# A change to a kernel

A Trainium2 kernel in Tile. Each change is traced through the code before it is run; then its result is given, and at the end why.

## The inputs

From the reference program:

~~~python
D_MODEL = 1024
BATCH = 1
SEQ = 256
DEPTH = 1
D_FF = 2816
A_HEADS = 8
A_HEAD_DIM = 64
A_WIDTH = A_HEADS * A_HEAD_DIM
MOBA_BLOCK = 256
MOBA_TOPK = 3
Q_CHUNK = 64
G_GROUPS = 8
G_CHUNK = 128
G_WIDTH = 512
G_GROUP_DIM = G_WIDTH // G_GROUPS
IN_WIDTH = 3 * A_WIDTH + 2 * G_WIDTH
N_BRANCHES = 2
EPS = 1e-6
kernel_name = "hybrid_moba_gmlp_macaron_block"
_drawn_inputs = setup_inputs
def setup_inputs(seed: int = 0) -> dict:
    key = jax.random.key(seed)
    ks = jax.random.split(key, 24)
    L, D = DEPTH, D_MODEL
    def w(k, shape, fan_in, mult=1.0):
        return jax.random.normal(k, shape, jnp.float32) * (mult * fan_in ** -0.5)
    def gain(k, shape):
        return 1.0 + 0.05 * jax.random.normal(k, shape, jnp.float32)
    def bias(k, shape, s=0.02):
        return s * jax.random.normal(k, shape, jnp.float32)
    return {
        "x": jax.random.normal(ks[0], (BATCH, SEQ, D), jnp.float32),
        "ffn1_norm": gain(ks[1], (L, D)),
        "ffn1_w_gate": w(ks[2], (L, D, D_FF), D),
        "ffn1_w_up": w(ks[3], (L, D, D_FF), D),
        "ffn1_w_down": w(ks[4], (L, D_FF, D), D_FF),
        "mix_norm": gain(ks[5], (L, D)),
        "w_in": w(ks[6], (L, D, IN_WIDTH), D),
        "gmlp_ln_g": gain(ks[7], (L, G_WIDTH)),
        "gmlp_ln_b": bias(ks[8], (L, G_WIDTH)),
        "gmlp_w_s": w(ks[9], (L, G_GROUPS, G_CHUNK, G_CHUNK), G_CHUNK, 0.5),
        "gmlp_b_s": 1.0 + bias(ks[10], (L, G_GROUPS, G_CHUNK), 0.05),
        "w_branch_attn": w(ks[11], (L, A_WIDTH, D), A_WIDTH),
        "w_branch_gmlp": w(ks[12], (L, G_WIDTH, D), G_WIDTH),
        "w_gate": w(ks[13], (L, D, N_BRANCHES * D), D),
        "b_gate": bias(ks[14], (L, N_BRANCHES * D)),
        "w_out": w(ks[15], (L, D, D), D),
        "ffn2_norm": gain(ks[16], (L, D)),
        "ffn2_w_gate": w(ks[17], (L, D, D_FF), D),
        "ffn2_w_up": w(ks[18], (L, D, D_FF), D),
        "ffn2_w_down": w(ks[19], (L, D_FF, D), D_FF),
        "final_norm": gain(ks[20], (D,)),
    }
def setup_inputs(seed=0):
    import zlib
    import numpy as np
    out = dict(_drawn_inputs(seed))
    spreads = {}
    factors = {'gmlp_ln_g': 8.0,
     'gmlp_ln_b': 34.678,
     'gmlp_b_s': 3.592,
     'b_gate': 8.0,
     'ffn2_norm': 3.061}
    for name, (base, spread) in spreads.items():
        noise = np.random.default_rng([zlib.crc32(name.encode()), seed]).standard_normal(out[name].shape)
        drawn = base * np.exp(spread * noise) if base else spread * noise
        out[name] = __import__('jax').numpy.asarray(drawn.astype(out[name].dtype))
    for name, factor in factors.items():
        out[name] = (out[name] * factor).astype(out[name].dtype)
    return out
~~~

## The kernel

This version passes the check below.

~~~python
from contextlib import ExitStack
import numpy as np
import concourse.bass as bass
import concourse.tile as tile
from concourse import mybir
from concourse._compat import with_exitstack
from concourse.masks import make_identity
F32 = mybir.dt.float32
F32R = mybir.dt.float32r
BF16 = mybir.dt.bfloat16
AF = mybir.ActivationFunctionType
ALU = mybir.AluOpType
AX = mybir.AxisListType
PSUM = bass.MemoryType.PSUM
P = 128
D = 1024
S = 256
NT = S // P
DFF = 2816
KB = D // P
FB = DFF // P
HEADS = 8
HD = 64
AW = HEADS * HD
GG = 8
GW = 512
EPS = 1e-6
UC = 256
CH = 256
NC = DFF // CH
FIRST = 2
RING = 5
RAW = 7
DEEP = RING - 1
ALONE = RING - 2
PAIRED = RING - 3
SEVEN = (0, 2, 4, 6)
REST = [k for k in range(FB) if k // 2 not in SEVEN]
PLAIN = len(REST) // 2
WARM = 17
@with_exitstack
def block_kernel(ctx, tc, t, out):
    nc = tc.nc
    consts = ctx.enter_context(tc.tile_pool(name="consts", bufs=1))
    rawp = ctx.enter_context(tc.tile_pool(name="rawp", bufs=RAW))
    sump = ctx.enter_context(tc.tile_pool(name="sump", bufs=2))
    wp = ctx.enter_context(tc.tile_pool(name="wp", bufs=RING))
    act = ctx.enter_context(tc.tile_pool(name="act", bufs=1))
    tmp = ctx.enter_context(tc.tile_pool(name="tmp", bufs=2))
    small = ctx.enter_context(tc.tile_pool(name="small", bufs=4))
    psum = ctx.enter_context(tc.tile_pool(name="psum", bufs=8, space=PSUM))
    dram = ctx.enter_context(tc.tile_pool(name="dram", bufs=1, space=bass.MemoryType.DRAM))
    def bank(name):
        return psum.tile([P, 512], F32, tag="ps", name=name)
    def by_32(x):
        return x.rearrange("p (q t) -> p q t", t=32)
    def h_block(c):
        return h[:, c // 4, :, c % 4 * 32:(c % 4 + 1) * 32]
    ROW = S + 2 * CH
    front = act.tile([P, 2 * FB * S], F32, tag="aT", name="front")
    def load_front(queue, k, end, c0=0, c1=ROW):
        a, b = KB * (k + c0 > 0) + k * ROW + c0, KB + (end - 1) * ROW + c1
        queue.dma_start(front[:, a:b], t["first"][:, a:b])
    load_front(nc.sync, 0, 1, 0, S + CH)
    load_front(nc.scalar, 0, 1, S + CH, ROW)
    load_front(nc.sync, 1, 2)
    ident = consts.tile([P, P], F32, name="ident")
    make_identity(nc, ident)
    nhalf = consts.tile([P, 1], F32, name="nhalf")
    nc.vector.memset(nhalf, -0.5)
    eps = consts.tile([P, 1], F32, name="eps")
    nc.vector.memset(eps, EPS)
    ones = consts.tile([P, P], F32R, name="ones")
    nc.scalar.activation(ones, ident, AF.Identity, scale=0.0, bias=1.0)
    warm = small.tile([P, 1], F32, tag="warm", name="warm", bufs=1)
    nc.scalar.activation(warm, nhalf, AF.Silu)
    zeros = act.tile([P, S], BF16, tag="ws", name="zeros")
    nc.vector.memset(zeros, 0.0)
    wps = bank("warm")
    for i in range(WARM):
        nc.tensor.matmul(wps[:, :S], zeros[:, :P], zeros, start=True, stop=True)
    units = []
    def add_units(name, n):
        first = len(units)
        units.extend((name, i) for i in range(n))
        return first
    f1 = add_units("f1", 2 * NC)
    f1d = []
    for n in range(PLAIN):
        if n < len(SEVEN):
            f1d.append((len(units), n))
            units.extend([("f1s", n, "single"), ("f1s", n, "sums")])
        f1d.append((len(units), None))
        units.append(("f1d", n))
    mq, mk, mgv = (len(units) + i for i in range(3))
    units.extend((name, i) for i in range(2) for name in ("q", "k", "gv"))
    mu, mv = (add_units(name, 2) for name in ("u", "v"))
    mg = add_units("gate", 8)
    mb = len(units)
    units.extend([("bg", 0), ("ba", 0), ("bg", 1), ("ba", 1)])
    mo = add_units("out", 4)
    f2 = add_units("f2", 2 * NC)
    f2d = []
    for i in range(FB // 2):
        f2d.append(len(units))
        units.extend([("f2d", i, "single"), ("f2d", i, "sums")] if i in SEVEN else [("f2d", i)])
    def kind(i):
        return units[i][2] if len(units[i]) > 2 else None
    parts, raws = {}, {}
    fetched, done_to = [2 * FIRST], [2 * FIRST]
    hold = [None]
    def unit_tile(i):
        a, b = t[units[i][0]].shape[2:]
        shape = {"single": [P, 3, 2, 512], "sums": [P, 4, 2, 512]}.get(kind(i), [P, a, 2, b])
        parts[i] = wp.tile(shape, F32R, tag="w", name=f"w{i}")
    def half(i, hf):
        a = t[units[i][0]].shape[2]
        return slice(hf * a // 2, (hf + 1) * a // 2)
    def fetch_to(n):
        while fetched[0] < min(n, hold[0] or n, 2 * len(units)):
            i, hf = divmod(fetched[0], 2)
            fetched[0] += 1
            if kind(i) == "sums":
                continue
            name, u = units[i][:2]
            _, p, a, b = t[name].shape
            raws[i, hf] = rawp.tile([P, a // 2, b], F32, tag="raw", name=f"raw{i}_{hf}")
            nc.sync.dma_start(raws[i, hf], t[name][u][:, half(i, hf), :])
    def split_half(later=False):
        i, hf = divmod(done_to[0], 2)
        if hf == 0:
            unit_tile(i)
        fetch_to(done_to[0] + RAW)
        done_to[0] += 1
        if kind(i):
            return quarters(i, hf)
        w, sl = parts[i], half(i, hf)
        return split(w[:, sl, 0, :], w[:, sl, 1, :], raws.pop((i, hf)), later)
    def quarters(i, hf):
        w = parts[i]
        if kind(i) == "single":
            r = raws[i, hf].rearrange("p one (n c) -> p (one n) c", c=512)
            r, to = (r, w[:, 1:3]) if hf else (r[:, :1], w[:, :1])
        else:
            if hf == 0:
                (a, b), (c, d) = ([r[:, 0, n:n + 512] for n in (0, 512)] for r in [raws.pop((i - 1, k)) for k in range(2)])
                for k in range(2):
                    raws[i, k] = sump.tile([P, 2, 512], F32, tag="sum", name=f"sum{i}_{k}")
                first, second = raws[i, 0], raws[i, 1]
                nc.vector.tensor_add(first[:, 0], a, b)
                nc.vector.tensor_add(first[:, 1], b, d)
                nc.vector.tensor_add(second[:, 0], first[:, 0], d)
                nc.vector.tensor_add(second[:, 1], second[:, 0], c)
            r, to = raws.pop((i, hf)), w[:, 2 * hf:2 * hf + 2]
        return split(to[:, :, 0, :], to[:, :, 1, :], r)
    def split_to(n):
        while done_to[0] < 2 * min(n, len(units)):
            split_half()
        fetch_to(done_to[0] + RAW)
    def unit(i, ahead=PAIRED):
        split_to(i + 1 + ahead)
        return parts[i]
    def mm_high(ps, st, both, first, last):
        nc.tensor.matmul(ps, st, both.rearrange("p two n -> p (two n)"), start=first, stop=last)
    def mm_low(ps, st, both):
        n = both.shape[-1]
        nc.tensor.matmul(ps[:, n:], st, both[:, 0, :], start=False, stop=False)
    def by_passes(sides, ks=range(KB), K=KB):
        for k in ks:
            if k < K - 1:
                for ps, of in sides:
                    (sh, _), both = of(k)
                    mm_high(ps, sh, both, k == 0, False)
        for k in ks:
            for ps, of in sides:
                (_, sl), both = of(k)
                mm_low(ps, sl, both)
        if K - 1 in ks:
            for ps, of in sides:
                (sh, _), both = of(K - 1)
                mm_high(ps, sh, both, False, True)
    def mm3(ps, st, mv_, first, last):
        (sh, sl), (mh, ml) = st, mv_
        nc.tensor.matmul(ps, sh, mh, start=first, stop=False)
        nc.tensor.matmul(ps, sh, ml, start=False, stop=False)
        nc.tensor.matmul(ps, sl, mh, start=False, stop=last)
    def split(hi, lo, src, later=False):
        nc.scalar.copy(hi, src)
        def rest():
            nc.vector.tensor_sub(lo, src, hi.bitcast(F32))
        return rest if later else rest()
    def alloc_T(name, tags):
        return [act.tile([P, 4, 2, S], F32R, tag=tag, name=f"{name}{c}") for c, tag in enumerate(tags)]
    def both_of(nT, k):
        return nT[k // 4][:, k % 4]
    def block_of(nT, k):
        return both_of(nT, k)[:, 0, :], both_of(nT, k)[:, 1, :]
    def in_order():
        return tc.manual_schedule(engines={mybir.EngineType.DVE, mybir.EngineType.Activation})
    squares = {}
    def square(two, pair, name, tag=None):
        if pair == 0:
            squares[name] = act.tile([P, KB, S], F32, tag=tag, name=f"sq{name}")
        to = squares[name][:, 2 * pair:2 * pair + 2, :]
        if len(two.shape) == 4:
            to = to.rearrange("p b (q t) -> p b q t", t=32)
        nc.scalar.activation(to, two, AF.Square, scale=D ** -0.5)
    def token_sums(name, engine=nc.vector):
        sq = squares[name]
        for n in (4, 2, 1):
            engine.tensor_add(sq[:, :n, :], sq[:, :n, :], sq[:, n:2 * n, :])
    def sum_parts(name):
        sq = squares[name]
        squares[name] = tmp.tile([P, 2, S], F32R, tag="hg", name=f"sqp{name}")
        split(squares[name][:, 0, :], squares[name][:, 1, :], sq[:, 0, :])
    def token_factors(name):
        ps = bank(f"sums{name}")
        nc.tensor.matmul(ps, ones, squares.pop(name).rearrange("p two n -> p (two n)"), start=True, stop=True)
        ms = small.tile([P, NT], F32, tag="ms", name=f"ms{name}")
        for j in range(NT):
            so_far = EPS
            for q in range(2):
                own = tmp.tile([P, P], BF16, tag="own", name=f"own{name}{j}{q}", bufs=1)
                to = ms[:, j:j + 1] if q else small.tile([P, 1], F32, tag="ms1", name=f"ms1{name}{j}")
                nc.vector.tensor_tensor_reduce(own, ps[:, q * S + j * P:q * S + (j + 1) * P], ident, 1.0, so_far,
                                               op0=ALU.mult, op1=ALU.add, accum_out=to)
                so_far = to
        r = small.tile([P, NT], F32, tag="rstd", name=f"rstd{name}")
        nc.gpsimd.tensor_tensor(r, ms, nhalf.to_broadcast([P, NT]), op=ALU.pow)
        return [r[:, j:j + 1] for j in range(NT)]
    HALVES = ((0, 512), (512, 512))
    def high_part(nT, c, gain):
        nc.scalar.activation(by_32(block_of(nT, c)[0]), h_block(c), AF.Identity, scale=gain[:, c:c + 1])
    def low_part(nT, c, gain):
        hi, low = block_of(nT, c)
        nc.vector.scalar_tensor_tensor(by_32(low), h_block(c), gain[:, c:c + 1], by_32(hi).bitcast(F32),
                                       op0=ALU.mult, op1=ALU.subtract)
    def down_features(i0, n_units, both_of_k, scale, gain, nT, name, free, near, behind):
        acc = [bank(f"acc{name}{c}") for c in range(KB)]
        K = 2 * n_units
        def blocks(cs, ks):
            def of(c):
                def at(k):
                    w, sl = parts[i0 + k // 2], slice(c * P, (c + 1) * P)
                    return (w[:, k % 2, 0, sl], w[:, k % 2, 1, sl]), both_of_k(k)
                return at
            by_passes([(acc[c], of(c)) for c in cs], ks, K)
        far = n_units - near
        for i in range(far):
            unit(i0 + i, ALONE if i == far - 1 else PAIRED)
            for cs in ((range(4), range(4, 6), range(6, KB)) if i == 0 else (range(KB),)):
                blocks(cs, (2 * i, 2 * i + 1))
            for then in behind[i:i + 1]:
                then()
        lows = []
        for c in range(KB):
            blocks([c], range(2 * far, K))
            for q in range(2):
                nc.vector.scalar_tensor_tensor(h_block(c), by_32(acc[c][:, q * S:(q + 1) * S]), scale, h_block(c),
                                               op0=ALU.mult, op1=ALU.add)
            high_part(nT, c, gain)
            if c:
                low_part(nT, c - 1, gain)
            if c in (4, KB - 1):
                lows.append(split_half(True))
            if c % 2:
                pair = h[:, c // 4, :, (c - 1) % 4 * 32:(c % 4 + 1) * 32]
                square(pair.rearrange("p q (b t) -> p b q t", t=32), c // 2, name, free)
        low_part(nT, KB - 1, gain)
        for rest in lows:
            rest()
        token_sums(name)
        sum_parts(name)
    def product(banks, name, key, st, w, last):
        first = key not in banks
        if first:
            banks[key] = bank(f"acc{name}" + "_".join(map(str, key)))
        mm3(banks[key], st, w, first, last)
    def seven(name, at, i, tokens_of, acc, shared, ahead=DEEP):
        a, b, d = tokens_of(2 * i, 0), tokens_of(2 * i + 1, 0), tokens_of(2 * i + 1, 1)
        last = i == SEVEN[-1]
        def of(w, n):
            return w[:, n, 0, :], w[:, n, 1, :]
        def form(n):
            return tuple(hidden.forms[i][:, n, two, :] for two in range(2))
        w = unit(at, ahead)
        product(shared, name, (1,), a, of(w, 0), last)
        product(acc, name, (0, 0), b, of(w, 1), False)
        product(acc, name, (0, 512), form(3), of(w, 2), False)
        w = unit(at + 1, ahead)
        product(shared, name, (5,), form(0), of(w, 0), last)
        product(shared, name, (7,), form(1), of(w, 1), last)
        product(shared, name, (6,), form(2), of(w, 2), last)
        product(acc, name, (1, 0), d, of(w, 3), False)
    def settle_seven(name, shared, scale, hh):
        p1, p5, p6, p7 = (shared[n,] for n in (1, 5, 6, 7))
        both = sump.tile([P, 2, 512], F32, tag="sum", name=f"both{name}")
        m, u = both[:, 0], both[:, 1]
        def add(x, by, j, c0):
            to = hh[:, j, c0:c0 + 512]
            nc.vector.scalar_tensor_tensor(to, x, by, to, op0=ALU.mult, op1=ALU.add)
        nc.scalar.copy(u, p1)
        add(p1, scale, 0, 0)
        nc.vector.tensor_add(u, p6, u)
        nc.vector.tensor_add(m, p7, u)
        add(m, scale, 1, 0)
        def rest():
            nc.vector.tensor_add(u, p5, u)
            add(u, -scale, 0, 512)
            nc.vector.tensor_add(m, p5, m)
            add(m, -scale, 1, 512)
        return rest
    def down(at, part_of, scale, hh, name, done, cuts, behind):
        acc, shared = {}, {}
        K = 2 * len(at)
        near = K - 4
        def add(ps, j, c0, n):
            sl = slice(c0, c0 + n)
            nc.vector.scalar_tensor_tensor(hh[:, j, sl], ps, scale, hh[:, j, sl], op0=ALU.mult, op1=ALU.add)
        def tokens_of(k, j):
            return tuple(p[:, j * P:(j + 1) * P] for p in part_of(k))
        def ends(j, c0, k):
            return k == (K - 1 if (c0, 512) in cuts[j] else near - 1)
        for i in range(len(at) - 2):
            if i in SEVEN:
                seven(name, at[i], i, tokens_of, acc, shared)
                if i == SEVEN[-1]:
                    settle_seven(name, shared, scale, hh)()
            else:
                w = unit(at[i], DEEP)
                for kk in range(2):
                    for j in range(NT):
                        for c0, n in HALVES:
                            product(acc, name, (j, c0), tokens_of(2 * i + kk, j),
                                    tuple(w[:, kk, two, c0:c0 + n] for two in range(2)), ends(j, c0, 2 * i + kk))
            for then in behind[i:i + 1]:
                then()
        for j in range(NT):
            for c0, n in HALVES:
                if (c0, n) not in cuts[j]:
                    add(acc[j, c0], j, c0, n)
        for j in range(NT):
            for hf, (c0, n) in enumerate(cuts[j]):
                whole = (c0, n) in HALVES
                ps = acc[j, c0] if whole else bank(f"end{name}{j}{c0}")[:, :n]
                for i in range(len(at) - 2, len(at)):
                    for kk in range(2):
                        k = 2 * i + kk
                        w = unit(at[i])
                        mm3(ps, tokens_of(k, j), tuple(w[:, kk, two, c0:c0 + n] for two in range(2)),
                            not whole and k == near, k == K - 1)
                add(ps, j, c0, n)
                done(hh, j, hf)
    def chunk(i0, nT, name, c, us=range(2), ps=None, apart=1, ahead=ALONE):
        if ps is None:
            ps = [bank(f"{name}_{c}{j}") for j in range(NT)]
        for u in us:
            w = unit(i0 + 2 * c + apart * u, ahead)
            for k in range(4):
                for j in range(NT):
                    st = tuple(p[:, j * P:(j + 1) * P] for p in block_of(nT, 4 * u + k))
                    mm3(ps[j], st, (w[:, k, 0, :], w[:, k, 1, :]), u + k == 0, u == 1 and k == 3)
        return ps
    def from_way(to, way):
        squares32 = way.rearrange("(q r) a n -> r q a n", r=32)
        for a in range(4):
            nc.sync.dma_start(to[32 * a:32 * a + 32], squares32[:, :, a, :])
    def by_token(way):
        return way.rearrange("(j p) a n -> p j (a n)", p=P)
    def settle_in(to, back):
        to = to.rearrange("p k two (q c) -> p two q k c", c=32)
        split(to[:, 0], to[:, 1], back.rearrange("p q (k c) -> p q k c", c=32))
    class Hidden:
        def __init__(self, name):
            self.name = name
            self.aT = act.tile([P, FB, 2, S], F32R, tag="aT", name=f"{name}h")
            self.turned, self.way, self.back, self.forms = {}, {}, {}, {}
        def glu(self, c, ps, rs):
            self.turned[c] = tmp.tile([P, NT, CH], F32, tag="hg", name=f"{self.name}t{c}")
            for j in range(NT):
                sg = tmp.tile([P, CH], F32, tag="s", name=f"{self.name}s{c}{j}")
                nc.scalar.activation(sg, ps[j][:, :CH], AF.Silu, scale=rs[j])
                a = tmp.tile([P, CH], F32, tag="a", name=f"{self.name}a{c}{j}")
                nc.vector.scalar_tensor_tensor(a, ps[j][:, CH:], rs[j], sg, op0=ALU.mult, op1=ALU.mult)
                nc.vector.transpose(self.turned[c][:, j, :], a)
        def blocks(self, p):
            return min(4, FB - 4 * p)
        def leave(self, c):
            p, e = divmod(c, 2)
            n = 32 * self.blocks(p)
            if e == 0:
                self.way[p] = dram.tile([S, 4, n], F32, name=f"{self.name}way{p}")
            nc.sync.dma_start(by_token(self.way[p])[:, :, CH * e:CH * (e + 1)], self.turned.pop(c))
        def arrive(self, p):
            n = 32 * self.blocks(p)
            beside = dict(tag="back", bufs=1) if n == P else dict(tag="hg")
            self.back[p] = tmp.tile([P, S // 32, n], F32, name=f"{self.name}back{p}", **beside)
            from_way(self.back[p], self.way.pop(p))
        def form_behind(self, c, tags):
            p, odd = divmod(c - 4, 2)
            for i in SEVEN if p >= 0 and not odd else ():
                if i // 2 == p:
                    n = SEVEN.index(i)
                    if n % 2 == 0:
                        self.two = act.tile([P, 2, 4, 2, P], F32R, tag=tags[n // 2], name=f"{self.name}forms{n}")
                    self.form(p, i % 2, self.two[:, n % 2])
        def form(self, p, e, to):
            def of(j, k):
                return self.back[p][:, 4 * j:4 * j + 4, 64 * e + 32 * k:64 * e + 32 * (k + 1)]
            f = tmp.tile([P, 4, P], F32, tag="form", name=f"{self.name}form{p}{e}", bufs=1)
            of_f = [f[:, n].rearrange("p (q c) -> p q c", c=32) for n in range(4)]
            nc.vector.tensor_sub(of_f[0], of(1, 1), of(1, 0))
            nc.vector.tensor_sub(of_f[1], of(0, 0), of(1, 0))
            nc.vector.scalar_tensor_tensor(of_f[2], of_f[0], -1.0, of(0, 0), op0=ALU.mult, op1=ALU.subtract)
            nc.vector.tensor_add(of_f[3], of_f[2], of(0, 1))
            split(to[:, :, 0, :], to[:, :, 1, :], f)
            self.forms[2 * p + e] = to
        def settle(self, p):
            settle_in(self.aT[:, 4 * p:4 * p + self.blocks(p)], self.back.pop(p))
        def move(self, c):
            if c:
                self.leave(c - 1)
            if c > 2:
                (self.arrive if c % 2 else self.settle)((c - 3) // 2)
        def rest(self):
            last = NC // 2
            def first():
                self.leave(NC - 1)
                self.arrive(last - 1)
                self.arrive(last)
            return [first, lambda: self.settle(last - 1), lambda: self.settle(last)]
    nT = alloc_T("n1", ("nA", "nB"))
    def inputs_of(rows):
        return rows.rearrange("p (k c) -> p k c", k=KB)[:, :, :S]
    for i in range(FIRST):
        unit_tile(i)
    for k in range(KB):
        if k > 1:
            load_front(nc.sync, k, k + 1)
        row = front[:, KB + k * ROW:KB + (k + 1) * ROW]
        x, w, g = row[:, :S], row[:, S:], front[:, k:k + 1]
        x_hi, x_lo = block_of(nT, k)
        hi, lo = (parts[k // 4][:, k % 4, q, :] for q in range(2))
        def x_high():
            nc.scalar.activation(x_hi, x, AF.Identity, scale=g)
        def x_low():
            nc.vector.scalar_tensor_tensor(x_lo, x, g, x_hi.bitcast(F32), op0=ALU.mult, op1=ALU.subtract)
        with in_order():
            x_high()
            if k == 0:
                nc.vector.tensor_copy(hi[:, :CH], w[:, :CH])
                nc.scalar.copy(hi[:, CH:], w[:, CH:])
            else:
                nc.scalar.copy(hi, w)
            x_low()
            for c in (slice(0, CH), slice(CH, 2 * CH)) if k == 0 else (slice(0, 2 * CH),):
                nc.vector.tensor_sub(lo[:, c], w[:, c], hi[:, c].bitcast(F32))
    fetch_to(2 * FIRST + 6)
    sums = [[bank(f"f1_0{j}") for j in range(NT)]]
    for k in range(KB):
        hi, lo = (parts[k // 4][:, k % 4, q, :] for q in range(2))
        st = [tuple(p[:, j * P:(j + 1) * P] for p in block_of(nT, k)) for j in range(NT)]
        for c in (slice(0, CH), slice(CH, 2 * CH)) if k == 0 else (slice(0, 2 * CH),):
            for j in range(NT):
                nc.tensor.matmul(sums[0][j][:, c], st[j][0], hi[:, c], start=k + c.start == 0, stop=False)
        for j in range(NT):
            nc.tensor.matmul(sums[0][j], st[j][1], hi, start=False, stop=False)
        for j in range(NT):
            nc.tensor.matmul(sums[0][j], st[j][0], lo, start=False, stop=k == KB - 1)
    with in_order():
        x = inputs_of(front[:, KB:KB + KB * ROW])
        split_to(f1 + 3)
        for pair in range(KB // 2):
            square(x[:, 2 * pair:2 * pair + 2, :], pair, "1", "nC")
        split_half()
        token_sums("1")
        split_half()
        sum_parts("1")
        sums.append(chunk(f1, nT, "f1", 1))
        rs = token_factors("1")
        sums.append(chunk(f1, nT, "f1", 2))
        hidden = Hidden("f1")
        for c in range(2):
            hidden.glu(c, sums[c], rs)
    ht1 = act.tile([P, NT, D], F32, tag="nD", name="ht1")
    for j in range(NT):
        nc.sync.dma_start(ht1[:, j, :], t["by_tokens"][j * P:(j + 1) * P, :])
    for c in range(2, NC):
        if c > 2:
            sums.append(chunk(f1, nT, "f1", c, ahead=DEEP))
            hidden.form_behind(c, ("h", "nC"))
            for moved in (1, 2, 3) if c == 3 else (c,):
                hidden.move(moved)
        hidden.glu(c, sums[c], rs)
    cols = consts.tile([P, 2 * KB + GG], F32, name="cols")
    nc.sync.dma_start(cols, t["cols"])
    gain2, gain3, bs = cols[:, :KB], cols[:, KB:2 * KB], cols[:, 2 * KB:]
    wsT = act.tile([P, GG, P], F32, tag="ws", name="wsT")
    nc.sync.dma_start(wsT, t["w_sT"])
    nc.gpsimd.affine_select(out=wsT, in_=wsT, compare_op=ALU.is_ge, fill=0.0, base=0,
                            pattern=[[0, GG], [1, P]], channel_multiplier=-1)
    mask = consts.tile([P, P], F32, name="mask")
    nc.gpsimd.memset(mask, 0.0)
    nc.gpsimd.affine_select(out=mask, in_=mask, compare_op=ALU.is_ge, fill=-3.0e38,
                            base=0, pattern=[[-1, P]], channel_multiplier=1)
    nT2 = alloc_T("n2", ("nA", "nB"))
    h = act.tile([P, 2, S // 32, P], F32, tag="h", name="h")
    with in_order():
        h_way = [dram.tile([S, 4, P], F32, name=f"hway{f}") for f in range(2)]
        means = {}
        def add(f, j, ps):
            x = ht1[:, j, f * 512:(f + 1) * 512]
            nc.vector.scalar_tensor_tensor(x, ps, 0.5, x, op0=ALU.mult, op1=ALU.add)
            turned_h = tmp.tile([P, NT, CH], F32, tag="hg", name=f"turnedh{f}{j}").rearrange("p a n -> p (a n)")
            nc.vector.transpose(turned_h, x)
            nc.sync.dma_start(by_token(h_way[f])[:, j], turned_h)
            ss = small.tile([P, 1], F32, tag="ss", name=f"ss2{f}{j}")
            sq = tmp.tile([P, 512], BF16, tag="sq", name=f"sq2{f}{j}", bufs=1)
            nc.scalar.activation(sq, x, AF.Square, scale=D ** -0.5, accum_out=ss)
            m = small.tile([P, 1], F32, tag="ms", name=f"ms2{f}{j}")
            nc.gpsimd.tensor_add(m, ss, means[j] if f else eps)
            means[j] = m
        def norm_parts(f):
            for c in range(4 * f, 4 * f + 4):
                high_part(nT2, c, gain2)
                low_part(nT2, c, gain2)
        rest = hidden.rest()
        acc, shared, settled = {}, {}, []
        def tokens_of(b, j):
            return tuple(p[:, j * P:(j + 1) * P] for p in (hidden.aT[:, b, 0, :], hidden.aT[:, b, 1, :]))
        for n, (at, s) in enumerate(f1d):
            ahead = 1 if len(SEVEN) * 2 - 2 <= n < len(SEVEN) * 2 else DEEP
            if s is not None:
                seven("down1", at, SEVEN[s], tokens_of, acc, shared, ahead)
                if s == len(SEVEN) - 1:
                    settled.append(settle_seven("down1", shared, 0.5, ht1))
            else:
                w = unit(at, ahead)
                slots = range(4 * units[at][1], 4 * units[at][1] + 4)
                ends = slots[-1] == 2 * len(REST) - 1
                for slot, j in [(x, j) for j in range(NT) for x in slots] if ends else [(x, j) for x in slots for j in range(NT)]:
                    f, b = divmod(slot, len(REST))
                    last = b == len(REST) - 1
                    product(acc, "down1", (j, f * 512), tokens_of(REST[b], j),
                            tuple(w[:, slot % 4, two, :] for two in range(2)), last)
                    if last:
                        add(f, j, acc[j, f * 512])
                        if j == NT - 1:
                            from_way(h[:, f], h_way[f])
                            if f == 0:
                                settled.pop()()
            for then in rest[n:n + 1]:
                then()
            if n == len(f1d) - 3:
                norm_parts(0)
        hold[0] = 2 * mg
        psq = chunk(mq, nT2, "q", 0, [0], apart=3)
        rs2 = []
        for j in range(NT):
            rs2.append(small.tile([P, 1], F32, tag=f"rstd2{j}", name=f"rstd2{j}", bufs=1))
            nc.gpsimd.tensor_tensor(rs2[j], means[j], nhalf, op=ALU.pow)
        psk = chunk(mk, nT2, "k", 0, [0], apart=3)
        norm_parts(1)
        psgv = chunk(mgv, nT2, "gv", 0, [0], apart=3)
        mixed = act.tile([P, 2 * FB, S], F32, tag="aT", name="mixed")
        mix_a, mix_b = mixed[:, :FB], mixed[:, FB:]
        def tokens(blocks):
            return blocks.rearrange("p (j a) t -> p j (a t)", j=NT)
        gates = tokens(mix_a[:, :2 * KB])
        gv, va, ut = tokens(mix_a[:, 16:20]), tokens(mix_b[:, 0:4]), tokens(mix_b[:, 4:8])
        lng, lnb = (mix[:, 20:22].rearrange("p a t -> p (a t)") for mix in (mix_a, mix_b))
        prob = [mix_b[:, 8:12, :].rearrange("p a (b n) -> p (a b) n", b=2), mix_b[:, 12:20, :]]
        gmT, = alloc_T("gm", ("nD",))
        gm_way, gm_turned = dram.tile([S, 4, P], F32, name="gmway"), (lng, lnb)
        on_way = [dram.tile([(j + 1) * P, 4, S], F32, name=f"on_way{j}") for j in range(NT)]
        turned, mix = [], []
        qk_way = [dram.tile([S, 4, P], F32, name=f"qkway{i}") for i in range(2)]
        qk_turned = [tokens(mix_b[:, b:b + 4]) for b in (8, 12)]
        def turn_qk(i, ps):
            by_tokens = tokens(mix_a[:, 8 + 4 * i:12 + 4 * i])
            for j in range(NT):
                nc.scalar.activation(by_tokens[:, j], ps[j], AF.Copy, scale=rs2[j])
                nc.vector.transpose(qk_turned[i][:, j], by_tokens[:, j])
        def scores(j):
            n = (j + 1) * P
            per = 512 // n
            pr2 = prob[j].rearrange("p (a two) n -> p a two n", two=2)
            for a0 in range(0, HEADS // 2, per):
                pair = [bank(f"sc{j}{a0}{two}") for two in range(2)]
                for a in range(per):
                    for two in range(2):
                        r = slice(two * HD, (two + 1) * HD)
                        c = slice((a0 + a) * 32, (a0 + a + 1) * 32)
                        nc.tensor.matmul(pair[two][:, a * n:(a + 1) * n], qT[r, a0 + a, j * P:(j + 1) * P],
                                         kT[r, :n // 32, c], start=True, stop=True)
                for two in range(2):
                    ps = pair[two].rearrange("p (a n) -> p a n", a=per)
                    to = pr2[:, a0:a0 + per, two, :]
                    if j:
                        nc.scalar.copy(to[:, :, :n - P], ps[:, :, :n - P])
                    nc.vector.tensor_add(to[:, :, n - P:], ps[:, :, n - P:],
                                         mask[:, None, :].to_broadcast([P, per, P]))
        def exponents(j):
            mx = small.tile([P, HEADS], F32, tag="mx", name=f"mx{j}")
            nc.vector.tensor_reduce(mx, prob[j], axis=AX.X, op=ALU.max)
            nm = small.tile([P, HEADS], F32, tag="nm", name=f"nm{j}")
            nc.vector.tensor_scalar(nm, mx, -(HD ** -0.5), None, op0=ALU.mult)
            sm = small.tile([P, HEADS], F32, tag="sm", name=f"sm{j}")
            for hd in range(HEADS):
                nc.scalar.activation(prob[j][:, hd, :], prob[j][:, hd, :], AF.Exp, bias=nm[:, hd:hd + 1],
                                     scale=HD ** -0.5, accum_out=sm[:, hd:hd + 1])
            return sm
        def probabilities(j, sm):
            n, pr = (j + 1) * P, prob[j]
            ri = small.tile([P, HEADS], F32, tag="ri", name=f"ri{j}")
            nc.vector.reciprocal(ri, sm)
            nc.vector.tensor_mul(pr, pr, ri[:, :, None].to_broadcast([P, HEADS, n]))
            turned.append(mix_a[:, 2 * KB:2 * KB + 4, :] if j == 0 else
                          act.tile([P, KB, S], F32, tag="nC", name="turned1"))
            nc.vector.transpose(turned[j].rearrange("p b (h c) -> p b h c", c=32),
                                pr.rearrange("p h (b c) -> p b h c", c=32))
        def to_keys(j):
            for b in range(4):
                nc.sync.dma_start(on_way[j][:, b, :].rearrange("(k r) n -> r k n", r=32),
                                  turned[j][32 * b:32 * (b + 1)])
        def by_keys(j):
            for t0 in range(j + 1):
                b0 = 8 + 4 * (j + t0)
                nc.sync.dma_start(mix_b[:, b0:b0 + 4, :], on_way[j][t0 * P:(t0 + 1) * P])
        def spatial():
            mix.extend(bank(f"mix{i}") for i in range(2))
            for g in range(GG):
                nc.tensor.matmul(mix[g // 4][:, g % 4 * P:(g % 4 + 1) * P], wsT[:, g, :],
                                 gv[:, :, g * HD:(g + 1) * HD], start=True, stop=True)
        def gated(j, i):
            c = slice(i * S, (i + 1) * S)
            m = tmp.tile([P, 4, HD], F32, tag="s", name=f"mixb{j}{i}")
            nc.vector.tensor_add(m, mix[i].rearrange("p (g j d) -> p j g d", g=4, j=NT)[:, j],
                                 bs[:, 4 * i:4 * i + 4, None].to_broadcast([P, 4, HD]))
            m2 = tmp.tile([P, S], F32, tag="a", name=f"gm{j}{i}")
            nc.vector.tensor_mul(m2, m.rearrange("p g d -> p (g d)"), ut[:, j, c])
            nc.vector.transpose(gm_turned[j][:, c], m2)
        def gate(g, ps):
            c = slice(g * 512, (g + 1) * 512)
            for j in reversed(range(NT)):
                nc.vector.scalar_tensor_tensor(gates[:, j, c], ps[j], rs2[j], gates[:, 0, c],
                                               op0=ALU.mult, op1=ALU.add)
                nc.scalar.activation(gates[:, j, c], gates[:, j, c], AF.Sigmoid)
        def attend(hp):
            po = bank(f"po{hp}")
            for a in range(2):
                hd = 2 * hp + a
                r, c = slice(a * HD, (a + 1) * HD), slice(hd * 32, (hd + 1) * 32)
                nc.tensor.matmul(po[r, :S], va[:, 0, hd * HD:(hd + 1) * HD], mix_b[:, 8:16, c],
                                 start=True, stop=False)
                nc.tensor.matmul(po[r, P:S], va[:, 1, hd * HD:(hd + 1) * HD], mix_b[:, 16:20, c],
                                 start=False, stop=True)
            split(aoT[:, hp, 0, :], aoT[:, hp, 1, :], po[:, :S])
        def layer_norm(j):
            st = small.tile([P, 6], F32, tag="st", name=f"st{j}")
            nc.vector.bn_stats(st, gv[:, j, :])
            mvr = small.tile([P, 2], F32, tag="mvr", name=f"mvr{j}")
            nc.vector.bn_aggr(mvr, st)
            ve = small.tile([P, 1], F32, tag="ve", name=f"ve{j}")
            nc.vector.tensor_scalar(ve, mvr[:, 1:2], EPS, None, op0=ALU.add)
            r = small.tile([P, 1], F32, tag="lnr", name=f"lnr{j}")
            nc.gpsimd.tensor_tensor(r, ve, nhalf, op=ALU.pow)
            nc.vector.scalar_tensor_tensor(gv[:, j, :], gv[:, j, :], mvr[:, 0:1], lng, op0=ALU.subtract, op1=ALU.mult)
            nc.vector.scalar_tensor_tensor(gv[:, j, :], gv[:, j, :], r, lnb, op0=ALU.mult, op1=ALU.add)
        chunk(mq, nT2, "q", 0, [1], psq, 3)
        turn_qk(0, psq)
        chunk(mk, nT2, "k", 0, [1], psk, 3)
        nc.sync.dma_start(by_token(qk_way[0]), qk_turned[0])
        turn_qk(1, psk)
        nc.sync.dma_start(by_token(qk_way[1]), qk_turned[1])
        q_back = tmp.tile([P, S // 32, P], F32, tag="back", name="qback", bufs=1)
        from_way(q_back, qk_way[0])
        qk = act.tile([P, 2, 4 * S], F32, tag="nC", name="qk")
        kT = qk[:, 1].rearrange("p (q c) -> p q c", q=S // 32)
        from_way(kT, qk_way[1])
        nc.sync.dma_start(lng, t["ln_g"].to_broadcast([P, GW]))
        nc.sync.dma_start(lnb, t["ln_b"].to_broadcast([P, GW]))
        hold[0] = None
        fetch_to(done_to[0] + RAW)
        chunk(mgv, nT2, "gv", 0, [1], psgv, 3)
        for j in range(NT):
            nc.scalar.activation(gv[:, j, :], psgv[j], AF.Gelu_apprx_tanh, scale=rs2[j])
        qT = qk[:, 0].rearrange("p (k t) -> p k t", k=4)
        nc.scalar.copy(qT.rearrange("p k (q c) -> p q k c", c=32), q_back.rearrange("p q (k c) -> p q k c", c=32))
        for j in range(NT):
            layer_norm(j)
        psu = chunk(mu, nT2, "u", 0, [0])
        chunk(mu, nT2, "u", 0, [1], psu)
        for j in range(NT):
            nc.scalar.activation(ut[:, j, :], psu[j], AF.Gelu_apprx_tanh, scale=rs2[j])
        scores(0)
        scores(1)
        spatial()
        psv = chunk(mv, nT2, "v", 0, [0])
        nc.sync.dma_start(gates[:, 0, :], t["b_gate"].to_broadcast([P, 2 * D]))
        sums = [exponents(j) for j in range(NT)]
        for j in range(NT):
            gated(j, 0)
        probabilities(0, sums[0])
        to_keys(0)
        chunk(mv, nT2, "v", 0, [1], psv)
        probabilities(1, sums[1])
        for j in range(NT):
            gated(j, 1)
            nc.scalar.activation(va[:, j, :], psv[j], AF.Copy, scale=rs2[j])
        to_keys(1)
        by_keys(0)
        for j in range(NT):
            nc.sync.dma_start(by_token(gm_way)[:, j], gm_turned[j])
        gate(0, chunk(mg, nT2, "g", 0))
        psg = chunk(mg, nT2, "g", 1, [0])
        by_keys(1)
        gm_back = tmp.tile([P, S // 32, P], F32, tag="back", name="gmback", bufs=1)
        from_way(gm_back, gm_way)
        gate(1, chunk(mg, nT2, "g", 1, [1], psg))
        gate(2, chunk(mg, nT2, "g", 2))
        settle_in(gmT, gm_back)
        gate(3, chunk(mg, nT2, "g", 3))
        m_way = [dram.tile([S, 4, UC // 4], F32, name=f"mway{p}") for p in range(4)]
        m_turned = {}
        m_back = [mix_b[:, b:b + 2].rearrange("p a (q n) -> p (a q) n", n=UC // 4) for b in (8, 10, 12, 14)]
        def branch(ps, w, of, j, c):
            for k in range(4):
                st = tuple(p[:, j * P:(j + 1) * P] for p in block_of([of], k))
                mm3(ps, st, tuple(w[:, k, two, c] for two in range(2)), k == 0, k == 3)
        def settle(p):
            for b in range(2):
                k = 2 * p + b
                settle_in(mT[k // 4][:, k % 4:k % 4 + 1], m_back[p][:, :, b * 32:(b + 1) * 32])
        def merge(hf):
            w = unit(mb + 2 * hf, ALONE)
            for j in range(NT):
                ps = bank(f"pg{hf}{j}")
                branch(ps, w, gmT, j, slice(512))
                m = gates[:, j, D + 512 * hf:D + 512 * (hf + 1)]
                nc.vector.tensor_mul(m, ps, m)
                if hf:
                    settle(j)
            w = unit(mb + 2 * hf + 1, PAIRED if hf else ALONE)
            for p in (2 * hf, 2 * hf + 1):
                m_turned[p] = tmp.tile([P, NT, UC], F32, tag="hg", name=f"mt{p}")
                for j in range(NT):
                    ps = bank(f"pa{p}{j}")[:, :UC]
                    branch(ps, w, aoT, j, slice((p % 2) * UC, (p % 2 + 1) * UC))
                    m = gates[:, j, p * UC:(p + 1) * UC]
                    nc.vector.tensor_mul(m, ps, m)
                    nc.vector.tensor_add(m, m, gates[:, j, D + p * UC:D + (p + 1) * UC])
                    nc.vector.transpose(m_turned[p][:, j], m)
                nc.sync.dma_start(by_token(m_way[p]), m_turned[p])
            for p in (2 * hf, 2 * hf + 1):
                from_way(m_back[p], m_way[p])
        aoT, = alloc_T("ao", ("nC",))
        for hp in range(4):
            attend(hp)
        merge(0)
        mT = alloc_T("mg", ("nA", "nB"))
        merge(1)
        nT3 = alloc_T("n3", ("nC", "nD"))
        down_features(mo, 4, lambda k: both_of(mT, k), 1.0, gain3, nT3, "3", "aT", 1,
                      [lambda: settle(2), lambda: settle(3)])
        hidden = Hidden("f2")
        sums = [chunk(f2, nT3, "f2", 0), chunk(f2, nT3, "f2", 1, [0])]
        rs = token_factors("3")
        chunk(f2, nT3, "f2", 1, [1], sums[1])
        squares32 = act.tile([P, KB, KB, 32], F32, tag="nB", name="squares32")
        for c in range(2):
            hidden.glu(c, sums[c], rs)
            for b in range(4 * c, 4 * c + 4):
                nc.vector.transpose(squares32[:, b].rearrange("p (f c) r -> p f c r", f=2),
                                    h[:, :, b, :].rearrange("p f (c r) -> p f c r", r=32))
    hd = dram.tile([S, D], F32, name="hd")
    ht = act.tile([P, NT, D], F32, tag="nA", name="ht")
    for c in range(2, NC):
        ps = chunk(f2, nT3, "f2", c, ahead=DEEP)
        if c == 2:
            hidden.move(1)
        hidden.form_behind(c, ("h", "nB"))
        hidden.move(c)
        hidden.glu(c, ps, rs)
        if c == 3:
            for a in range(4):
                nc.sync.dma_start(hd[:, a * UC:(a + 1) * UC].rearrange("(b c) n -> c b n", c=32),
                                  squares32[32 * a:32 * a + 32].rearrange("p b k r -> p b (k r)"))
        elif c == 5:
            for j in range(NT):
                nc.sync.dma_start(ht[:, j, :], hd[j * P:(j + 1) * P, :])
        elif c == 7:
            gain4 = act.tile([P, D], F32, tag="ws", name="gain4")
            nc.sync.dma_start(gain4, t["final_norm"].to_broadcast([P, D]))
    last_cuts = (HALVES, ((0, 512), (512, 256), (768, 256)))
    ms, o = {}, {}
    def done3(new, j, i):
        c0, n = last_cuts[j][i]
        sl = slice(c0, c0 + n)
        if i == 0:
            o[j] = act.tile([P, 2 * D], F32, tag=f"n{'CD'[j]}", name=f"o{j}")
        last = c0 + n == D
        ss = small.tile([P, 1], F32, tag="ss", name=f"ss4{j}{i}")
        sq = tmp.tile([P, 512], BF16, tag="sq", name=f"sq4{j}{i}", bufs=1)
        if last:
            nc.vector.tensor_tensor_reduce(sq[:, :n], new[:, j, sl], new[:, j, sl], 1.0 / D, ms[j],
                                           op0=ALU.mult, op1=ALU.add, accum_out=ss)
        else:
            nc.scalar.activation(sq[:, :n], new[:, j, sl], AF.Square, scale=D ** -0.5, accum_out=ss)
        nc.vector.tensor_mul(o[j][:, sl], new[:, j, sl], gain4[:, sl])
        if not last:
            m = small.tile([P, 1], F32, tag="ms", name=f"ms4{j}{i}")
            nc.gpsimd.tensor_add(m, ss, ms[j] if i else eps)
            ms[j] = m
            return
        r = small.tile([P, 1], F32, tag="rstd", name=f"rstd4{j}")
        nc.gpsimd.tensor_tensor(r, ss, nhalf, op=ALU.pow)
        y, rows = o[j][:, :D], slice(j * P, (j + 1) * P)
        if j == 0:
            nc.scalar.activation(y[:, :512], y[:, :512], AF.Copy, scale=r)
            nc.gpsimd.tensor_mul(y[:, 512:], y[:, 512:], r.to_broadcast([P, 512]))
            nc.sync.dma_start(out[rows, :512], y[:, :512])
            nc.sync.dma_start(out[rows, 512:], y[:, 512:])
        else:
            nc.scalar.activation(y[:, :384], y[:, :384], AF.Copy, scale=r)
            nc.scalar.dma_start(out[rows, :384], y[:, :384])
            for a, b in ((384, 704), (704, D)):
                nc.vector.tensor_scalar(y[:, a:b], y[:, a:b], r, None, op0=ALU.mult)
                nc.sync.dma_start(out[rows, a:b], y[:, a:b])
    down(f2d, lambda k: (hidden.aT[:, k, 0, :], hidden.aT[:, k, 1, :]), 0.5, ht, "h3", done3, last_cuts,
         hidden.rest())
def _packed(inputs):
    def cols(w, k, c):
        kk, n = w.shape
        return w.reshape(kk // P, P, n // c, c).transpose(2, 1, 0, 3)
    def by_half(w):
        return w.reshape(2, KB // 2, P, -1).transpose(0, 2, 1, 3)
    def rows(w):
        kk, n = w.shape
        return w.reshape(kk // (2 * P), 2, P, n).transpose(0, 2, 1, 3)
    def columns(g, n):
        return g.reshape(n, P).T
    a = {k: np.asarray(v) for k, v in inputs.items()}
    order = np.arange(D).reshape(4, KB, P // 4).transpose(1, 0, 2).reshape(-1)
    x = a["x"][0][:, order]
    w_in = a["w_in"][0][order]
    pairs = {n: np.stack([a[f"ffn{n}_w_{of}"][0][order].reshape(D, NC, CH) for of in ("gate", "up")], 2)
             for n in (1, 2)}
    by_k = np.concatenate([x.reshape(S, KB, P).transpose(2, 1, 0),
                           pairs[1][:, 0].reshape(KB, P, 2 * CH).transpose(1, 0, 2)], 2)
    hidden = np.concatenate([p * 512 + np.arange(32 * 4 * n).reshape(4, n, 32).transpose(1, 0, 2).reshape(-1)
                             for p in range(-(-FB // 4)) for n in [min(4, FB - 4 * p)]])
    four = np.arange(512).reshape(4, 4, P // 4).transpose(1, 0, 2).reshape(-1)
    merged = np.concatenate([p * UC + np.arange(UC).reshape(4, 2, P // 4).transpose(1, 0, 2).reshape(-1)
                             for p in range(4)])
    def chunks(w):
        return w.reshape(2, 4, P, -1, 512).transpose(3, 0, 2, 1, 4).reshape(-1, P, 4, 512)
    turned = np.arange(D).reshape(4, 2, 4, P // 4).transpose(1, 0, 2, 3).reshape(-1)
    down1 = a["ffn1_w_down"][0][hidden][:, turned]
    first = np.concatenate([columns(a["ffn1_norm"][0][order], KB), by_k.reshape(P, -1)], 1)
    got = {
        "first": first,
        "f1": chunks(pairs[1]), "f2": chunks(pairs[2]),
        "by_tokens": a["x"][0][:, turned],
        "f1s": rows(down1)[list(SEVEN)],
        "f1d": down1.reshape(FB, P, 2, 512)[REST].transpose(2, 0, 1, 3).reshape(PLAIN, 4, P, 512).transpose(0, 2, 1, 3),
        "f2d": rows(a["ffn2_w_down"][0][hidden]),
        "q": by_half(w_in[:, :AW][:, four]), "k": by_half(w_in[:, AW:2 * AW][:, four]),
        "v": by_half(w_in[:, 2 * AW:3 * AW]),
        "u": by_half(w_in[:, 3 * AW:3 * AW + GW]), "gv": by_half(w_in[:, 3 * AW + GW:]),
        "gate": chunks(a["w_gate"][0][order]),
        "ba": cols(a["w_branch_attn"][0], AW, 512), "bg": cols(a["w_branch_gmlp"][0][four], GW, 512),
        "out": rows(a["w_out"][0][merged][:, order]),
        "cols": np.concatenate([columns(a["mix_norm"][0][order], KB), columns(a["ffn2_norm"][0][order], KB),
                                a["gmlp_b_s"][0].T], 1),
        "b_gate": a["b_gate"],
        "final_norm": a["final_norm"][None],
        "ln_g": a["gmlp_ln_g"], "ln_b": a["gmlp_ln_b"],
        "w_sT": a["gmlp_w_s"][0].transpose(2, 0, 1),
    }
    return {k: np.ascontiguousarray(v) for k, v in got.items()}
def kernel(**inputs):
    import concourse.bacc as bacc
    from concourse.bass_utils import run_bass_kernel_spmd
    nc = bacc.Bacc("TRN2", target_bir_lowering=False, num_devices=1, dynamic_dma_scratch_size=1024)
    arrays, t = {}, {}
    for name, a in _packed(inputs).items():
        arrays[f"in_{name}"] = a
        t[name] = nc.dram_tensor(f"in_{name}", a.shape, mybir.dt.from_np(a.dtype), kind="ExternalInput").ap()
    out = nc.dram_tensor("out_dram", (S, D), F32, kind="ExternalOutput").ap()
    with tile.TileContext(nc) as tc:
        with tc.manual_schedule(engines={mybir.EngineType.PE, mybir.EngineType.SP}):
            block_kernel(tc, t, out)
    r = run_bass_kernel_spmd(nc, [arrays], core_ids=[0])
    return r.results[0]["out_dram"].reshape(1, S, D)
~~~

## The check

Each version is built for the chip and then run in the instruction-level simulator with its race detector on. The run must end, and the outputs must be finite and agree with the reference within bounds. A version can fail by a data race, a semaphore race, a deadlock, NaN or inf, wrong values, a read of memory that it has not written, or a refusal by the build. The simulator fills memory that was never written with NaN and refuses most reads of bytes that still belong to an earlier tile. Tile gives a tile its slot at its first write; tiles of one tag take their slots in the order in which the code first writes them, while other ready work may be reordered; a deadlock over slots is found when the kernel is built.

## Change 1, to the kernel above

~~~diff
--- before.py
+++ after.py
@@ -184,6 +184,27 @@
         nc.tensor.matmul(ps, sh, mh, start=first, stop=False)
         nc.tensor.matmul(ps, sh, ml, start=False, stop=False)
         nc.tensor.matmul(ps, sl, mh, start=False, stop=last)
+    wrote = {}
+    def half_product(key, ps, st, mv_, lower, first, last):
+        rows = slice(P // 2, P) if lower else slice(P // 2)
+        (sh, sl), (mh, ml) = st, mv_
+        for i, (s, m) in enumerate(((sh, mh), (sh, ml), (sl, mh))):
+            ins = nc.tensor.matmul(ps, s[rows], m[rows], start=first and i == 0, stop=last and i == 2)
+            was = wrote.get(key)
+            if i == 0 and was and was[0] != lower:
+                tc.add_manual_dep(ins.ins, was[1].ins.name,
+                                  mybir.DependencyInfo(mybir.DependencyClass.Sync, mybir.DependencyReason.DATA),
+                                  reason="one half at a time")
+            if i == 2:
+                wrote[key] = lower, ins
+            yield
+    def quad(jobs):
+        a, b, c, d = jobs
+        for step, (x, y) in enumerate(((a, b), (c, d), (b, a), (d, c))):
+            late = step > 1
+            for _ in zip(half_product(*x[:4], False, x[4] and not late, x[5] and late),
+                         half_product(*y[:4], True, y[4] and not late, y[5] and late)):
+                pass
     def split(hi, lo, src, later=False):
         nc.scalar.copy(hi, src)
         def rest():
@@ -329,10 +350,15 @@
             else:
                 w = unit(at[i], DEEP)
                 for kk in range(2):
-                    for j in range(NT):
-                        for c0, n in HALVES:
-                            product(acc, name, (j, c0), tokens_of(2 * i + kk, j),
-                                    tuple(w[:, kk, two, c0:c0 + n] for two in range(2)), ends(j, c0, 2 * i + kk))
+                    k = 2 * i + kk
+                    jobs = []
+                    for j, c0 in ((0, 0), (1, 512), (0, 512), (1, 0)):
+                        first = (j, c0) not in acc
+                        if first:
+                            acc[j, c0] = bank(f"acc{name}{j}{c0}")
+                        jobs.append(((name, j, c0), acc[j, c0], tokens_of(k, j),
+                                     tuple(w[:, kk, two, c0:c0 + 512] for two in range(2)), first, ends(j, c0, k)))
+                    quad(jobs)
             for then in behind[i:i + 1]:
                 then()
         for j in range(NT):
~~~

### Trace

1. The diff, in order.
- Hunk 1a adds the dict `wrote` and the generator `half_product`. It issues three matmuls on partitions 0:64 or 64:128 of both operands into one PSUM bank, and sometimes adds a manual Sync edge.
- Hunk 1b adds `quad`, which pairs four jobs over four steps, one upper half beside one lower half.
- Hunk 2 replaces the 2x2 loop over `product` in the non-seven branch of `down` with four jobs and `quad`. It touches the `acc` banks, `w` from `unit(at[i], DEEP)` and `hidden.aT`. No pool, tag or shape of a tile changes.

2. Operands. `s` comes from `p[:, j * P:(j + 1) * P]`, so `s[rows]` is [64,128] in F32R. `m` is `w[:, kk, two, c0:c0 + 512]`, and `m[rows]` is [64,512]. Both start at partition 0, or both at 64, and the output is [128,512] fp32, exactly one 2 KiB bank. Starts 0 and 64 are legal row tile positions. `scores` also slices at 0 and 64, but in F32, so whether F32R is equally allowed has to rest on the hardware rules. The Trainium skill's TensorE page ties the row position to the start partition and names no dtype exclusion for row tiling; the PSUM page's float32r remark concerns the column group, and here all 128 columns are used. No illegality is shown.

3. Generators. `zip` calls x, y, x, y, x, y, then x once more, which ends it. Does y lose its last bookkeeping line? `wrote[key] = lower, ins` runs at i == 2 before the `yield`, so the third pull of y already records it. Six matmuls are emitted per step and 24 per quad. Each job gets three products on each half, so the contraction covers all 128 rows once.

4. Argument unpacking. A job is `((name, j, c0), bank, st, mv, first, last)`. `*x[:4]` fills key, ps, st, mv_; then come lower, first, last. The steps are (a,b), (c,d), (b,a), (d,c). Each job therefore appears once in steps 0-1 and once in steps 2-3: a is upper then lower, b lower then upper, c upper then lower, d lower then upper. `late = step > 1` matches this.

5. Start flags. The first trip, i = 0, is a seven. It creates shared 1, acc(0,0), acc(0,512), shared 5, 7, 6, then acc(1,0), each with start=True. At i = 1, kk = 0, only (1,512) is missing. It is job b, with `first` true. At step 0 its lower half opens with start=True on its i == 0 matmul, which clears and then sets the bits of its bank on all 128 output partitions. At step 2 the upper half has `first` false and adds. The other three keys are present, so no start clears the seven's sums. Each group owns its bank, so no start touches another group.

6. Banks. There are four acc banks and four shared ones, eight for `bufs=8`. (1,512) remains the eighth tile written, as before. At i = 6 `settle_seven` reads the shared banks, while acc stays live. Nothing about slot order moved, so slots give no new cycle.

7. Stop flags and the end. K = 22, near = 18, `len(at) - 2` = 9, so the plain trips are i = 1, 3, 5, 7, 8. For (1,512), `cuts[1]` lacks the key, so it ends at k = 17: i = 8, kk = 1, step 2, upper half, i == 2. The later `add(acc[1,512], ...)` reads it. The other three end in the near part with k = 21. Is the read of (1,512) ordered behind both halves? The same page says matmuls complete in program order even across concurrent tiles, so waiting on the last writer covers the lower half too.

8. Row tiles in one bank. The Trainium skill's PSUM page warns that two TensorE writes from different row tiles into one bank × quadrant can collide, and that software must synchronise them. Within a step, x and y use different banks: a/b, c/d, b/a, d/c. Across steps at i = 1, kk = 0:
- step 2, b upper: `was` = (True, b's third lower matmul), sides differ, edge added.
- step 2, a lower: `was` = (False, a's third upper matmul), edge added.
- step 3: d upper and c lower, likewise.

At kk = 1, step 0, a upper follows a lower from kk = 0, and b lower follows b upper; both get edges. Step 1 does the same for c and d. The i = 1, 2 matmuls of a half follow their own i == 0 matmul in the in-order stream, so the wait on the first protects them.

9. Is the edge effective and in the right direction? The call is `add_manual_dep(ins.ins, was[1].ins.name, ... Sync ...)`. If the first argument were the predecessor, the edge would point backwards against the fixed PE order and make a cycle. The documented `issue_after` adds edges "to `ins` from each instruction" issued later, so the from side is the dependent one, as used here. The class is Sync, not NoSync, so a completion wait is expected on PE's own semaphore. The awaited matmul always precedes the waiter in PE order, so the wait can be met. Whether a same-engine Sync edge always yields a wait is builder behaviour that the printed lines do not show.

10. Full-height matmuls between quads. At i = 2 `seven` writes (0,0), (0,512) and (1,0) with K = 128, after halves from i = 1. It does not consult `wrote`, so no edge precedes it. A full matmul occupies all four row groups, both previously used halves included, and it cannot enter rows still streaming the earlier one. In reverse, at i = 3 a upper follows full writes, with only the stale edge to the i = 1 half. The upper rows are shared with the full matmul. The measured collision is for different row tiles of one tiling mode; 128-row against 64-row tiles is not that case, and the row ranges overlap rather than being disjoint. The Trainium skill does not say how a mode switch behaves, so a modest doubt stays.

11. Near part. `mm3` with full rows continues acc(0,0), (0,512) and (1,0), again full after half, as in step 10. The `end` banks are new and only full height. Their slots come from the shared banks, which `settle_seven` has read at i = 6, unchanged.

12. Key lifetime. `wrote` is keyed by (name, j, c0), and only `down` with "h3" calls `quad`, each key keeping one bank throughout. No stale instruction of another tile can be picked up. `w` and `hidden.aT` are written by `split` and `settle_in` before use; sliced reads stay inside tracked tiles. f1's down loop is untouched.

13. Values. The three high/low products over two 64-row halves sum to the same quantity; only the fp32 order differs.

14. Weighing. Start, stop, coverage and bank pairing all come out right. The riskiest new access is the second half's write into a bank that the opposite row tile has just written. It is closed by the Sync edge under `if i == 0 and was and was[0] != lower`. What remains is the full/half alternation and whether the builder honours the same-engine edge; failure there would be a PSUM race. The forecast is a pass.

Verdict before the run: it passes the check (chance of passing: 73 in 100).

### Result

The version failed with a data race.

~~~text
PsumBankConflict: PSUM bank conflict (core 0): PE WRITE(acch31512_4064) and the earlier PE WRITE(acch31512_4064) both use PSUM bank 2, partitions 0-31, and nothing orders them: the earlier instruction is PE instruction #2117 and engine PE is only synchronized with PE instructions through #2090. PSUM collision: two Tensor Engine matmuls from different row tiles (stationary operands at SBUF partitions 64 and 0, tiling mode 64x128) write the same PSUM bank quadrant (partitions 0-127 and 0-127) without ordering. The PE array runs different row tiles of one tiling mode concurrently; on trn2 this is NRT error 1004 (PSUM_COLLISION) at 4 or more fp32 columns per matmul and silently wrong sums at 1-2 columns.
Prior Instruction I-4070 :  PE Matmult out=[dt.float32@acch31512_4064_set:[[512, 128], [1, 512]]] in=[dt.float32r@w87_3910_set+262656:[[4096, 64], [1, 512]], dt.float32r@f2h_3010_set+722304:[[11264, 64], [1, 128]]] start_tensor_calc=False stop_tensor_calc=False tile_size=(64, 128) tile_position=(64, 0) 
Current Instruction I-4077 :  PE Matmult out=[dt.float32@acch31512_4064_set:[[512, 128], [1, 512]]] in=[dt.float32r@w87_3910_set+512:[[4096, 64], [1, 512]], dt.float32r@f2h_3010_set+1152:[[11264, 64], [1, 128]]] start_tensor_calc=False stop_tensor_calc=False tile_size=(64, 128) tile_position=(0, 0) 
~~~

## Trying a fix

The message names two PE writes to `acch31512`, job b. At i = 1, kk = 0 the prior one, #2117, is its third lower matmul of step 0 (partition 64); the current one is its first upper matmul of step 2 (partition 0). `was[0] != lower` holds, so `add_manual_dep` ran, yet PE is synchronized with itself only through #2090. The change's same-engine `Sync` edge thus supplied no completion wait, likely because the builder counts queue order as enough. Every change of half rests on that call. A repair can supply a wait through another engine: a DVE read of one column of the bank waits for the old half, and the new half's write must wait for that read. Separate banks per half do not fit beside the four shared ones.

~~~diff
--- before.py
+++ after.py
@@ -190,12 +190,10 @@
         (sh, sl), (mh, ml) = st, mv_
         for i, (s, m) in enumerate(((sh, mh), (sh, ml), (sl, mh))):
-            ins = nc.tensor.matmul(ps, s[rows], m[rows], start=first and i == 0, stop=last and i == 2)
-            was = wrote.get(key)
-            if i == 0 and was and was[0] != lower:
-                tc.add_manual_dep(ins.ins, was[1].ins.name,
-                                  mybir.DependencyInfo(mybir.DependencyClass.Sync, mybir.DependencyReason.DATA),
-                                  reason="one half at a time")
+            if i == 0 and wrote.get(key, lower) != lower:
+                seen = small.tile([P, 1], F32, tag="ms1", name="seen")
+                nc.vector.tensor_copy(seen, ps[:, :1])
+            nc.tensor.matmul(ps, s[rows], m[rows], start=first and i == 0, stop=last and i == 2)
             if i == 2:
-                wrote[key] = lower, ins
+                wrote[key] = lower
             yield
     def quad(jobs):
~~~

The read depends on the bank's earlier matmuls and the next matmul on the read, so PE waits through DVE at all 38 changes of half. Tag `ms1` exists and is idle here, so no space is added. `attend` already reads columns whose last matmul had stop=False, which supports reading a partial sum. Reads follow their writers in trace order and form no cycle. Full-height writes beside half ones remain the main doubt. Chance of passing: 86 in 100.

The patched version stopped with an error in the simulator.

~~~text
RuntimeError: Attempt to read from psum tensor acch31512_4064 but that data is in the middle of an accumulation group. 
~~~

### A second try, on top of the first

The run shows no bank conflict, but the first patch fell short: the simulator stops when `tensor_copy(seen, ps[:, :1])` reads `acch31512_4064`. Job b's first read comes at i = 1, kk = 0, step 2, after three lower matmuls. Its group began with start=True and closes only at i = 8, kk = 1, since `ends` gives k = 17, so the read lies inside it. `attend` was no support: its last matmul has stop=True before `split` reads. Every other change of half reads an open group too, so moving one read cures nothing. The wait can pass through DVE without touching PSUM. A DVE copy of `nhalf` can depend by a `Sync` edge on the old half's last matmul, and the new half's first matmul on that copy. Both edges cross engines, unlike the change's own.

~~~diff
--- before.py
+++ after.py
@@ -185,5 +185,5 @@
         nc.tensor.matmul(ps, sh, ml, start=False, stop=False)
         nc.tensor.matmul(ps, sl, mh, start=False, stop=last)
-    wrote = {}
+    wrote, ended = {}, {}
     def half_product(key, ps, st, mv_, lower, first, last):
         rows = slice(P // 2, P) if lower else slice(P // 2)
@@ -192,8 +192,15 @@
             if i == 0 and wrote.get(key, lower) != lower:
                 seen = small.tile([P, 1], F32, tag="ms1", name="seen")
-                nc.vector.tensor_copy(seen, ps[:, :1])
-            nc.tensor.matmul(ps, s[rows], m[rows], start=first and i == 0, stop=last and i == 2)
+                passed = nc.vector.tensor_copy(seen, nhalf)
+                tc.add_manual_dep(passed.ins, ended[key].ins.name,
+                                  mybir.DependencyInfo(mybir.DependencyClass.Sync, mybir.DependencyReason.DATA),
+                                  reason="old half done")
+            ins = nc.tensor.matmul(ps, s[rows], m[rows], start=first and i == 0, stop=last and i == 2)
+            if i == 0 and wrote.get(key, lower) != lower:
+                tc.add_manual_dep(ins.ins, passed.ins.name,
+                                  mybir.DependencyInfo(mybir.DependencyClass.Sync, mybir.DependencyReason.DATA),
+                                  reason="one half at a time")
             if i == 2:
-                wrote[key] = lower
+                wrote[key], ended[key] = lower, ins
             yield
     def quad(jobs):
~~~

DVE waits for the third matmul of the old half, and PE waits for DVE before the new half, so the two row tiles are ordered and no open group is read. All 38 copies follow their matmuls in trace order, so no cycle arises, and `ms1` adds no space. The doubts are whether a manual edge across engines becomes a semaphore wait, and the alternation of full and half heights, on which no message has yet borne. Chance of passing: 76 in 100.

The patched version passed the check.

The run confirms that the new order satisfies the race detector; the patched version was not run on a chip. The patch cures the fault and keeps the pairing. It gives up some freedom: each copy sits in DVE's queue until its half ends. "All 38 copies" is false, as is "all 38 changes of half": four keys with 20 halves, and so 19 changes, each make 76. The two edges of a pair were not tested apart.

## Why change 1 failed

The rule that decides the case comes from the message and the Trainium skill's PSUM page: different row tiles of one tiling mode that write one bank and quadrant need synchronisation between them. Before the change `product` issued full-height matmuls through `mm3`, so `down` had no two row tiles to keep apart.

The hazard class is real. Whether this pair would overlap on a chip is unclear (not run), since six matmuls, three on each half, lie between and matmuls start and complete in program order.

The trace in hindsight. Step 8 finds the reported pair in its line on "step 2, b upper". It went wrong in its conclusion, "so the wait on the first protects them": it took the recorded edge for a wait. Step 9 then assumed "a completion wait is expected on PE's own semaphore" and called the rest builder behaviour, yet step 14 named that edge as what closes the risk. Both ends of the edge are `nc.tensor.matmul` instructions. Tile leaves two TensorE instructions to queue order, which is known not to suffice across row tiles. That should have made a same-engine edge the main suspect.

The direction argued in step 9 holds: the patched version keeps the dependent instruction first. The pairing, start and stop counts of steps 3 to 7 also hold. Step 10's doubt about full-height products beside half-height ones applies equally to the patched version, which keeps that alternation; the simulator accepts it, and a chip was not run.

To carry over. When a change splits matmuls into row tiles that write the same quadrant of one PSUM bank, check that a completion wait or an explicit drain really stands between the writes of different row tiles of one tiling mode; a recorded dependency from one PE instruction to another is not evidence of either.
